# A change to a kernel

A Trainium2 kernel in raw Bass. Each change is traced through the code before it is run; then its result is given, and at the end why.

## The inputs

From the reference program:

~~~python
D_MODEL = 1024
BATCH = 1
SEQ = 512
DEPTH = 2
DEC_BATCH = 8
DEC_SEQ = 16
PAST_LEN = 512
CHUNK = 64
N_EVEN = (DEPTH + 1) // 2
N_ODD = DEPTH // 2
HEAD_DIM = 64
MIX_WIDTH = D_MODEL
FOX_WIDTH = MIX_WIDTH // 2
FOX_HEADS = FOX_WIDTH // HEAD_DIM
RW_WIDTH = MIX_WIDTH - FOX_WIDTH
RW_HEADS = RW_WIDTH // HEAD_DIM
W_LORA = 64
A_LORA = 64
G_LORA = 128
FOX_COLS = 3 * FOX_WIDTH + FOX_HEADS
RW_OFF_W = 3 * RW_WIDTH
RW_OFF_A = RW_OFF_W + W_LORA
RW_OFF_G = RW_OFF_A + A_LORA
RW_COLS = RW_OFF_G + G_LORA
EVEN_IN = FOX_COLS + RW_COLS
Q_BLOCK = 128
GM_CHUNK = 128
GM_GROUPS = 8
GM_WIDTH = D_MODEL
GM_GDIM = GM_WIDTH // GM_GROUPS
D_FF = 2816
FFN_RES_SCALE = 0.5
RMS_EPS = 1e-6
LN_EPS = 1e-5
GN_EPS = 64e-5
kernel_name = 'fox_rwkv7_gmlp_streaming_step'
~~~

The reference program's inputs, by name, type and shape:

~~~text
x_prompt: float32 [1, 512, 1024]
x_sample: float32 [8, 16, 1024]
cache_fox_k: float32 [1, 8, 512, 8, 64]
cache_fox_v: float32 [1, 8, 512, 8, 64]
cache_fox_logf: float32 [1, 8, 512, 8]
state_rwkv: float32 [1, 8, 8, 64, 64]
state_rwkv_shift: float32 [1, 8, 1, 1792]
norm_g: float32 [2, 6, 1024]
ffn_w_in: float32 [2, 2, 1024, 5632]
ffn_w_out: float32 [2, 2, 2816, 1024]
even_w_in: float32 [1, 1024, 3336]
fox_bf: float32 [1, 8]
rw_mu: float32 [1, 1792]
rw_w0: float32 [1, 512]
rw_w2: float32 [1, 64, 512]
rw_a0: float32 [1, 512]
rw_a2: float32 [1, 64, 512]
rw_g2: float32 [1, 128, 512]
rw_kk: float32 [1, 512]
rw_ka: float32 [1, 512]
rw_rk: float32 [1, 8, 64]
rw_ln_g: float32 [1, 512]
rw_ln_b: float32 [1, 512]
even_w_out: float32 [1, 1024, 1024]
gm_w_in: float32 [1, 1024, 2048]
gm_ln_g: float32 [1, 1024]
gm_ln_b: float32 [1, 1024]
gm_w_s: float32 [1, 8, 128, 128]
gm_b_s: float32 [1, 8, 128]
gm_w_out: float32 [1, 1024, 1024]
~~~

## The kernel

This version passes the check below. Parts that the changes do not touch are left out, as marked.

~~~python
import math
from contextlib import ExitStack
import concourse.bass as bass
from concourse import mybir
F32 = mybir.dt.float32
F32R = mybir.dt.float32r
ALU = mybir.AluOpType
ACT = mybir.ActivationFunctionType
AX = mybir.AxisListType.X
P = 128
D = 1024
KD = D // P
# ... lines 13 to 15 left out
TOK = TT * P
HALF = TOK // 2
# ... lines 18 to 36 left out
ATT = {"tri_ones": 512, "tri_streams": P, "causal": P}
def columns(table):
    at, out = 0, {}
    for name, n in table.items():
        out[name] = slice(at, at + n)
# ... lines 42 to 58 left out
RW_ACT = {
    "first": """
        tanh_w+ tanh_g+ kk_sq+ sig_w+ sig_a+ ts0 ts1 p+ p_inv+ gate+ ts2 ts3 log+ inverse+
    """.split(),
    "prompt": """
        tanh_w+ tanh_g+ t_first hi-- b_tok k_tok v_tok a_tok y1a2 y1b2 sig_w+ G y1a3 y1b3 sig_a+
        kk_sq+ gate+ y1a4 y1b4 y_sq- p+ p_inv+ y1a5 y1b5 log+ y_log- y1a6 y1b6 y_inverse- inverse+ W
# ... lines 66 to 115 left out
def build(nc, io):
    ctx = ExitStack()
    with ctx:
        def sb(name, shape, dt=F32):
            return ctx.enter_context(nc.sbuf_tensor(name, shape, dt))
        def sem(name):
            return ctx.enter_context(nc.semaphore(name))
        x = sb("x", [P, TT, D])
        y = sb("y", [P, TT, D])
        act_hi = sb("act_hi", [P, KD, TOK], F32R)
        act_lo = sb("act_lo", [P, KD, TOK], F32R)
        with ExitStack() as gated_stage:
            u_bias = gated_stage.enter_context(nc.sbuf_tensor("u_bias", [P, KD, TOK], F32))
        pair_raw = [sb(f"pair_raw{i}", [P, KD, P]) for i in range(2)]
# ... lines 130 to 146 left out
        ident = sb("ident", [P, P])
# ... lines 148 to 158 left out
        with ExitStack() as even:
            def eb(name, shape, dt=F32):
                return even.enter_context(nc.sbuf_tensor(name, shape, dt))
# ... lines 162 to 165 left out
            with ExitStack() as fox:
                def fb(name, shape, dt=F32):
                    return fox.enter_context(nc.sbuf_tensor(name, shape, dt))
# ... lines 169 to 172 left out
                esum, rsum = fb("esum", [P, 8]), fb("rsum", [P, 8])
# ... lines 174 to 185 left out
            with ExitStack() as wkv:
                def wb(name, shape, dt=F32):
                    return wkv.enter_context(nc.sbuf_tensor(name, shape, dt))
# ... lines 189 to 201 left out
        with ExitStack() as odd:
            def ob(name, shape):
                return odd.enter_context(nc.sbuf_tensor(name, shape, F32))
            u_cols = ob("u_cols", [P, KD, TOK])
            ws, ws_t = ob("ws", [P, KD, P]), ob("ws_t", [P, KD, P])
            ws_new, ws_new_t = ob("ws_new", [P, KD, P]), ob("ws_new_t", [P, KD, P])
            ln_g, ln_b = ob("ln_g", [P, D]), ob("ln_b", [P, D])
            bs, bs_new = ob("bs", [1, KD, P]), ob("bs_new", [1, KD, P])
            ln_stat = ob("ln_stat", [P, 7, TT])
            gain_cols = ob("gain_cols", [P, KD])
        gated = [xn[i].rearrange("p (g t) -> p g t", t=P) for i in range(2)]
        f_rows, c8 = xn_buf[0:FOXH, 0:TOK], xn_buf[0:FOXH, D:D + SEQ]
        c8_memory = nc.dram_tensor("forget_sums", [1, FOXH * SEQ], F32, kind="Internal").ap()
        att = {n: att_const[:, ATT_AT[n]] for n in ATT}
        tri_ones, tri_streams, causal = (att[n] for n in ("tri_ones", "tri_streams", "causal"))
        yflat = y[:, :, :].rearrange("p t d -> p (t d)")
        ktok = yflat[:, 0:TT * FOXW].rearrange("p (t c) -> p t c", c=FOXW)
        last_rows = yflat[0:9, 2560:2560 + 14 * P]
        prev = [norm_buf[:, D * i:D * i + 1 + TOK] for i in range(2)]
# ... lines 221 to 227 stand in the diff
        kt_cache = [pair_raw[i][:, :, :].rearrange("p (a k) c -> p a (k c)", a=2) for i in range(2)]
        prob2, prob_t2 = xn_buf[:, 0:TOK], xn_buf[:, TOK:2 * TOK]
        c_all, out2 = xn_buf[0:NSEQ * FOXH, 2 * TOK:3 * TOK], xn_buf[:, 3 * TOK:3 * TOK + P]
        rwc = {n: rw_const[:, RWC_AT[n]] for n in RWC if "reset" not in n}
        two_heads, eye, stream_rows = (rwc[n] for n in ("two_heads", "eye", "stream_rows"))
        def level_mask(lv):
            return rwc["levels"][:, (lv - 1) * HEAD:lv * HEAD]
        rows_raw = f_all[:, :, :].rearrange("p a b -> p (a b)")
        par_rows, shift_rows = rows_raw[0:42, 0:P], rows_raw[0:NSEQ * 14, P:2 * P]
        mu_shift, mu_rest = c8_buf[:, 0:14 * NSEQ].rearrange("p (i s) -> p i s", s=NSEQ), c8_buf[:, P:P + 14]
        t0, t5, t1, t3, t6, t7, t8 = (yflat[:, 512 * i:512 * i + 512] for i in range(7))
        t2_prompt = yflat[:, 3584:4104].rearrange("p (n c) -> p n c", c=1 + HEAD)
        t2_streams = yflat[:, 4104:4648].rearrange("p (n c) -> p n c", c=1 + NEW)
        prompt_state = state[1]
        gB_even, gK = (norm_buf[:, D * i:D * i + D].rearrange("p (h c) -> p h c", h=8) for i in range(2))
        gB = [gB_even, gB_odd]
        q_inv, t_inv, y1, lt_even = (norm_buf[:, 512 * i:512 * i + 512] for i in range(4, 8))
        lt_m = [lt_even, lt_odd]
        b_tok, k_tok, v_tok, a_tok = (xn_buf[:, 512 * i:512 * i + 512] for i in range(4))
        raw0, raw1 = (pair_raw[i][:, :, :].rearrange("p k c -> p (k c)") for i in range(2))
# ... lines 248 to 253 left out
        ps = ctx.enter_context(nc.psum_tensor("ps", [P, 8, 512], F32))
# ... lines 255 to 267 left out
        s_out = sem("outputs_summed")
        s_evict = sem("outputs_read")
        s_gpost = sem("g_post_loaded")
        s_gpre = sem("g_pre_loaded")
        s_sq = [sem("post_squares"), sem("pre_squares")]
        s_rt = [sem("post_root"), sem("pre_root")]
        s_rc = [sem("post_reciprocal"), sem("pre_reciprocal")]
        s_yg = [sem("y_times_gain_low"), sem("y_times_gain_high")]
        s_bias = sem("root_bias")
        s_xnew = sem("x_updated")
        s_xn = sem("xn_written")
        s_tr = sem("xn_transposed")
        s_ahi = sem("act_hi_written")
        s_alo = sem("act_lo_written")
        s_store, s_rsp = sem("y_stored"), sem("prompt_state_stored")
        s_f_raw, s_f_hi, s_f_split, s_f_mm = (sem(n) for n in ("f_raw_loaded", "f_hi_written", "f_split", "f_products"))
        s_att_const, s_z, s_fa, s_logf = (sem(n) for n in ("att_const_loaded", "f_logits", "f_functions", "logf_done"))
# ... lines 285 to 292 stand in the diff
        s_rwd, s_rwa, s_rwe, s_rwp = (sem(f"rw_{n}_steps") for n in ("dve", "act", "pe", "pool"))
        s_gm, s_ws0, s_wt, s_wt_read = (sem(n) for n in (
            "spatial_loaded", "ws_new_cleared", "spatial_turned", "spatial_read"))
        s_mean, s_vsq, s_vroot, s_vinv, s_offset, s_v, s_v_gain, s_v_new, s_new_v = (sem(n) for n in (
            "v_mean", "v_squares", "v_root", "v_inverse", "v_offset", "v_normalised", "new_v_times_gain", "new_v_done",
            "new_v_stored"))
        s_early, s_ub, s_ug, s_gu = (sem(n) for n in ("early_rows_loaded", "u_times_bias", "u_times_gain", "gain_part"))
        s_spatial, s_gated, s_ghi, s_glo = (sem(n) for n in ("spatial_products", "gated", "gated_hi", "gated_lo"))
        s_f_read, s_fall, s_call, s_callr = (sem(n) for n in (
            "f_rows_copied", "f_all_loaded", "c_all_summed", "c_all_read"))
        s_sel0, s_sel, s_qb0, s_qkn = (sem(n) for n in ("sel_all_cleared", "sel_all_set", "q_blocks_cleared", "qk_new_set"))
        s_kc = [sem(f"k_cache{i}_loaded") for i in range(2)]
        s_vc = [sem(f"v_cache{i}_loaded") for i in range(2)]
        s_tk, s_kta, s_ktd = (sem(n) for n in ("cache_turned", "kt01_read", "kt23_read"))
        s_sc2, s_mn2, s_ex2, s_rs2, s_pt2, s_ptr2 = (sem(n + "2") for n in (
            "scores", "minimum", "exponentials", "row_sum_inverse", "prob_turned", "prob_t_read"))
        s_o2, s_on2, s_ot2, s_oh2, s_ol2 = (sem(n + "2") for n in (
            "products", "products_scaled", "products_turned", "fox_hi", "fox_lo"))
        block = ctx.enter_context(nc.Block())
# ... lines 312 to 317 left out
        def sp_pair(sp, n, src_of):
            for c in range(2):
                sp.wait_ge(s_pair_lo[c], n + 1)
                sp.dma_start(pair_raw[c][:, :, :], src_of(c)).then_inc(s_pair_raw[c], 16)
# ... lines 322 to 335 left out
        def act_split_pair(act, c, n):
            act.wait_ge(s_pair_raw[c], (n + 1) * 16)
            act.wait_ge(s_pair_mm[c], n + 1)
            act.activation(pair_hi[c][:, :, :], pair_raw[c][:, :, :], ACT.Copy).then_inc(s_pair_hi[c], 1)
        def dve_split_pair(dve, c, n):
            dve.wait_ge(s_pair_hi[c], n + 1)
            dve.tensor_tensor(pair_lo[c][:, :, :], pair_raw[c][:, :, :], pair_hi[c][:, :, :].bitcast(F32),
                              ALU.subtract).then_inc(s_pair_lo[c], 1)
# ... lines 344 to 358 left out
        def dve_split_row(dve, i, base):
# ... lines 360 to 364 left out
            dve.tensor_tensor(row_lo[i % n][:, :], raw, row_hi[i % n][:, :].bitcast(F32),
                              ALU.subtract).then_inc(s_row_lo, 1)
        def pe_pair(pe, n):
            for c in range(2):
                pe.wait_ge(s_pair_lo[c], n + 2)
                pe.wait_ge(s_pair_read[c], n + 1)
                for k in range(KD):
                    for w, a in ((pair_hi, act_hi), (pair_hi, act_lo), (pair_lo, act_hi)):
                        for h in range(2):
                            mm = pe.matmul(ps[:, 2 * c + h, 0:HALF], w[c][:, k, :],
                                           a[:, k, h * HALF:(h + 1) * HALF],
                                           start=(k == 0 and w is pair_hi and a is act_hi),
# ... lines 377 to 383 left out
        def pe_first_pair(pe, n, m=None):
            for h in range(2):
                at = HALF if m is None else P * tiles_first(m)
                cols = slice(at, TOK) if h else slice(0, at)
                if m is not None:
                    pe.wait_ge(s_alo, 5 * m + (TT if h else tiles_first(m)))
                for c in range(2):
# ... lines 391 to 393 left out
                    for k in range(KD):
# ... lines 395 to 398 left out
                        for w, a in ((pair_hi, act_hi), (pair_hi, act_lo), (pair_lo, act_hi)):
                            mm = pe.matmul(ps[:, 2 * c + h, 0:cols.stop - cols.start], w[c][:, k, :], a[:, k, cols],
                                           start=(k == 0 and w is pair_hi and a is act_hi),
# ... lines 402 to 536 left out
        def dve_ffn(dve, f):
            for c in range(FF_CHUNKS):
                n0, r0, h0, g0 = ffn_counts(f"ffn{f}", c)
                hb = hid_base(f, c)
                def tile(j, last, m=None):
# ... lines 542 to 553 left out
                    dve.tensor_tensor(halves(hid_lo, j), hid[:, :, :], halves(hid_hi, j).bitcast(F32),
                                      ALU.subtract).then_inc(s_hid_lo, 1)
# ... lines 556 to 569 left out
                def evict(g, t):
# ... lines 571 to 575 left out
                    else:
                        dve.wait_ge(s_evict, g0 * TT + 1)
                        dve.tensor_tensor(dst, dst, ps[:, bank, :], ALU.add).then_inc(s_evict, 1)
# ... lines 579 to 604 left out
        def act_turned(act, m, t):
            act.wait_ge(s_tr, 5 * m + t + 1)
            b = TURN_BANKS[t]
            act.activation(act_hi[:, :, t * P:(t + 1) * P],
# ... lines 609 to 655 left out
        def dve_turned(dve, m, t):
            dve.wait_ge(s_ahi, 5 * m + t + 1)
            b = TURN_BANKS[t]
            cols = slice(t * P, (t + 1) * P)
            dve.tensor_tensor(act_lo[:, :, cols],
                              ps[:, b:b + 2, :].rearrange("p a (k c) -> p (a k) c", c=P),
                              act_hi[:, :, cols].bitcast(F32), ALU.subtract).then_inc(s_alo, 1)
# ... lines 663 to 675 left out
        def dve_norm(dve, m, scale, evict):
            dve.wait_ge(s_sq[0], 10 * (m - 1) + TT)
            dve.tensor_scalar(stat[:, 7, :], stat[:, 0, :], 1 / D / scale ** 2, RMS_EPS / scale ** 2,
                              ALU.mult, ALU.add).then_inc(s_bias, 1)
            dve.wait_ge(s_gpost, 16 * m)
            for s in range(TT):
# ... lines 682 to 695 left out
                dve.scalar_tensor_tensor(out=x[:, s, :], in0=y[:, s, :], scalar=stat[:, 2, s:s + 1],
                                         in1=x[:, s, :], op0=ALU.mult, op1=ALU.add).then_inc(s_xnew, 1)
# ... lines 698 to 708 left out
        def pe_turn(pe, m, t):
# ... lines 710 to 714 left out
            for k in range(KD):
                mm = pe.transpose(ps[:, b + k // 4, k % 4 * P:(k % 4 + 1) * P],
                                  xn[t % 2][:, k * P:(k + 1) * P], ident[:, :])
            mm.then_inc(s_tr, 1)
        def sp_norm_gains(sp, m):
            layer, i = divmod(m, 3)
            if m:
# ... lines 722 to 725 left out
                sp.dma_start(g_post[:, :], io["norm_g"][pl, 2 * pi + 1:2 * pi + 2, :].broadcast_to([P, D]))\
                  .then_inc(s_gpost, 16)
            if m < NORMS:
                if m:
                    sp.wait_ge(s_xn, 5 * m)
                sp.dma_start(g_pre[:, :], io["norm_g"][layer, 2 * i:2 * i + 1, :].broadcast_to([P, D]))\
# ... lines 732 to 735 left out
        def sp_even_in(sp):
# ... lines 737 to 739 left out
            sp.dma_start(bf_all[:, :], io["fox_bf"].broadcast_to([P, FOXH])).then_inc(s_f_raw, 16)
# ... lines 741 to 749 left out
            sp.dma_start(att_const[:, :], io["att_const"]).then_inc(s_att_const, 16)
# ... lines 751 to 758 left out
            for k in range(KD):
# ... lines 760 to 764 left out
                if 2 <= k < 6:
                    pair = slice(2 * SEQ * (k - 2), 2 * SEQ * (k - 1))
                    sp.dma_start(norm_buf[:, pair], c8_memory[:, pair].broadcast_to([P, 2 * SEQ])).then_inc(s_cr, 16)
        def pe_even_in(pe):
# ... lines 769 to 771 left out
            pe.transpose(ps[:, 5, 0:42], par_rows[:, :], ident[0:42, 0:42])
            pe.transpose(ps[:, 5, 128:240], shift_rows[:, :], ident[0:112, 0:112]).then_inc(s_par, 1)
            pe.wait_ge(s_f_split, 1)
            for h in range(2):
                cols = slice(h * HALF, (h + 1) * HALF)
                for k in range(KD):
                    for w, a in ((f_hi, act_hi), (f_hi, act_lo), (f_lo, act_hi)):
                        mm = pe.matmul(ps[0:FOXH, 6 + h, 0:HALF], w[:, k, :], a[:, k, cols],
                                       start=(k == 0 and w is f_hi and a is act_hi),
# ... lines 781 to 785 left out
            for t in range(TT):
                mm = pe.transpose(ps[:, 4, t * FOXH:(t + 1) * FOXH], f_rows[:, t * P:(t + 1) * P],
                                  ident[0:FOXH, 0:FOXH])
# ... lines 789 to 791 left out
            def turn_keys(t):
                if t >= 2:
                    pe.wait_ge(s_kt_read, t - 1)
                for p in range(4):
                    mm = pe.transpose(ps[:, 6 + t % 2, p * P:(p + 1) * P], qk[:, 4 + p, t * P:(t + 1) * P], ident[:, :])
# ... lines 797 to 799 left out
            pe.wait_ge(s_att_const, 16)
# ... lines 801 to 812 left out
            def turn_last(columns):
                for i in columns:
                    mm = pe.transpose(ps[0:9, 1 + i // 4 % 3, i % 4 * P:(i % 4 + 1) * P], last_cols[:, i, :], ident[:, :])
# ... lines 816 to 826 left out
            pe_rows(pe, KD, 1, r0, g0, act_hi, act_lo, beside_rows, pairs_read=n0 + NQK + NRW + 1)
# ... lines 828 to 884 left out
        def dve_even_in(dve):
            n0, r0, g0 = (before("even_in", i) for i in range(3))
            dve.wait_ge(s_f_hi, 1)
            dve.tensor_tensor(f_lo[:, :, :], f_raw[:, :, :], f_hi[:, :, :].bitcast(F32), ALU.subtract)\
# ... lines 889 to 910 left out
            dve.tensor_tensor(logf[:, :, :], ps[:, 4, 0:TT * FOXH].rearrange("p (t h) -> p t h", h=FOXH),
                              bf_all[:, :].rearrange("p (o h) -> p o h", o=1).broadcast_to([P, TT, FOXH]),
                              ALU.add).then_inc(s_z, 1)
# ... lines 914 to 917 left out
            dve.tensor_scalar(mu_rest, par[:, 0:14], -1.0, 1.0, ALU.mult, ALU.add)
            dve.tensor_tensor(mu_shift, ps[:, 5, 128:240].rearrange("p (s i) -> p i s", s=NSEQ),
                              par[:, 0:14].rearrange("p (i o) -> p i o", o=1).broadcast_to([P, 14, NSEQ]),
# ... lines 921 to 924 left out
            dve.scalar_tensor_tensor(out=logf[:, :, :], in0=logf[:, :, :], scalar=0.0, in1=f_tmp[:, :, :],
                                     op0=ALU.min, op1=ALU.subtract).then_inc(s_logf, 1)
# ... lines 927 to 929 left out
            for j in range(NRW):
# ... lines 931 to 941 left out
                for c in range(2):
# ... lines 943 to 947 left out
                    dve.scalar_tensor_tensor(out=halves(rw, i), in0=wide(2 * c), scalar=mu_rest[:, i:i + 1],
                                             in1=prev[c][:, 0:TOK].rearrange("p (a b) -> p a b", a=2),
                                             op0=ALU.mult, op1=ALU.add).then_inc(s_pair_read[c], 1)
# ... lines 951 to 963 left out
                    dve.tensor_copy(last_rows[:, 12 * P:14 * P], ps[0:9, 1, 0:2 * P]).then_inc(s_kt_read, 1)
            for t in (0, 2, 4):
                wait_output(dve, 0, t, KD, r0, g0)
                dve.tensor_copy(vtok[:, t, :], ps[:, EVEN_BANKS[t], :]).then_inc(s_evict, 1)
        def sp_even_outputs(sp):
            sp.wait_ge(s_evict, (before("even_in", 2) + 1) * TT + 1)
            store(sp, io["fv_p"][0, 0].rearrange("(t p) h d -> p t (h d)", p=P), vtok[:, 0:4, :])
            store(sp, io["fv_s"][0].rearrange("s t h d -> (s t) (h d)"), vtok[:, 4, :])
            sp.wait_ge(s_kt_read, TT)
            store(sp, io["fk_p"][0, 0].rearrange("(t p) h d -> p t (h d)", p=P), ktok[:, 0:4, :])
            store(sp, io["fk_s"][0].rearrange("s t h d -> (s t) (h d)"), ktok[:, 4, :])
            sp.wait_ge(s_kt_read, TT + 2)
            store(sp, io["rsh_p"][0, 0], last_rows[0:1, :])
            store(sp, io["rsh_s"][0].rearrange("s o c -> (s o) c"), last_rows[1:9, :])
            sp.wait_ge(s_logf, 1)
            store(sp, io["fl_p"][0, 0].rearrange("(t p) h -> p t h", p=P), logf[:, 0:4, :])
            store(sp, io["fl_s"][0].rearrange("s t h -> (s t) h"), logf[:, 4, :])
# ... lines 981 to 1017 stand in the diff
                        dve.wait_ge(s_pt, 2 * (n - 1))
                    dve.tensor_tensor_reduce(out=prob[n % 2][h][:, 0:kl], in0=ps[:, b + h, 0:kl],
# ... lines 1020 to 1053 stand in the diff
                if n >= 2:
                    pe.wait_ge(s_bs, 2 * n - 2)
# ... lines 1056 to 1074 stand in the diff
                pe.wait_ge(s_pta, n + 1)
                pe.wait_ge(s_ptd, n + 1)
                if n >= 2:
                    pe.wait_ge(s_ol, n - 1)
                for k in range(qt + 1):
                    for h in range(2):
                        mm = pe.matmul(ps[64 * h:64 * h + 64, 6 + n % 2, 0:P],
                                       vtok[:, k, p * P + 64 * h:p * P + 64 * h + 64],
                                       prob_t[h][:, k * P:(k + 1) * P], start=(k == 0), stop=(k == qt))
                mm.then_inc(s_o, 1)
# ... lines 1085 to 1093 stand in the diff
                    turn(n)
        flat = ps[:, :, :].rearrange("p b c -> p (b c)")
        def sp_streams(sp):
            sp.wait_ge(s_par, 1)
            for b in range(NSEQ):
                sp.dma_start(f_all[:, :, FOXH * b:FOXH * b + FOXH],
                             io["cache_fox_logf"][0, b].rearrange("(t p) h -> p t h", p=P)).then_inc(s_fall, 16)
            sp.wait_ge(s_store, sum(stores))
            sp.dma_start(new_mask, io["new_mask"].rearrange("p (b c) -> p b c", c=P)).then_inc(s_att_const, 16)
            for b in range(NSEQ):
                slot = b % 2
                if b == 1:
                    sp.wait_ge(s_ol, PSTEPS)
                if b == 2:
                    sp_rwkv_loads(sp)
                if b >= 2:
                    sp.wait_ge(s_tk, 2 * (b - 1))
                sp.dma_start(k_cache[slot], io["cache_fox_k"][0, b].rearrange("(t p) h d -> p t (h d)", p=P))\
# ... lines 1112 to 1116 left out
        def pe_streams(pe):
            def keys(b):
# ... lines 1119 to 1122 left out
                for p in range(4):
# ... lines 1124 to 1127 left out
                    for k in range(4):
                        mm = pe.transpose(ps[:, p, k * P:(k + 1) * P], k_cache[b % 2][:, k, p * P:(p + 1) * P],
                                          ident[:, :])
                    if p % 2:
                        mm.then_inc(s_tk, 1)
            def forgets():
                pe.wait_ge(s_fall, 16 * NSEQ)
                rows = slice(0, NSEQ * FOXH)
# ... lines 1136 to 1142 left out
            def scores(b):
                pe.wait_ge(s_kta, b + 1)
                pe.wait_ge(s_ktd, b + 1)
                for p in range(4):
                    pe.matmul(ps[32 * p:32 * p + 32, 4, :], q_blocks[:, b, p, :], kt_cache[p // 2][:, p % 2, :],
                              start=True, stop=False, skip_group_check=True)
                for p in range(4):
                    pe.matmul(ps[32 * p:32 * p + 32, 5, 0:P], q_blocks[:, b, p, :], k_new[:, p, :],
                              start=True, stop=False, skip_group_check=True)
                pe.matmul(ps[:, 4, :], sel_all[:, b, :], c_all[:, 0:SEQ], start=False, stop=True, skip_group_check=True)
                pe.matmul(ps[:, 5, 0:P], sel_all[:, b, :], c_all[:, SEQ:TOK], start=False, stop=False,
                          skip_group_check=True)
                pe.matmul(ps[:, 5, 0:P], ident[:, :], new_mask[:, b, :], start=False, stop=True,
                          skip_group_check=True).then_inc(s_sc2, 1)
            def turn(b):
# ... lines 1158 to 1161 left out
                for k in range(5):
                    mm = pe.transpose(flat[:, 6 * 512 + k * P:6 * 512 + (k + 1) * P], prob2[:, k * P:(k + 1) * P],
                                      ident[:, :])
# ... lines 1165 to 1174 left out
            def turn_out(b):
                pe.wait_ge(s_on2, b + 1)
                pe.transpose(ps[:, 7, P:2 * P], out2, ident[:, :]).then_inc(s_ot2, 1)
            pe.wait_ge(s_ol, PSTEPS)
            pe.wait_ge(s_att_const, 32)
# ... lines 1180 to 1184 left out
            scores(0)
            for b in range(NSEQ):
# ... lines 1187 to 1191 left out
                if b + 1 < NSEQ:
                    scores(b + 1)
# ... lines 1194 to 1199 left out
        def act_streams(act):
# ... lines 1201 to 1211 left out
            def turned(b):
                act.wait_ge(s_pt2, b + 1)
                if b:
                    act.wait_ge(s_o2, b)
                act.activation(prob_t2[:, :], flat[:, 6 * 512:6 * 512 + TOK], ACT.Copy).then_inc(s_ptr2, 1)
            def outputs(b):
                act.wait_ge(s_ot2, b + 1)
                act.activation(diagonal(act_hi, 0, b), products(0), ACT.Copy)
                act.activation(diagonal(act_hi, 1, b), products(1), ACT.Copy).then_inc(s_oh2, 1)
# ... lines 1221 to 1224 left out
            for b in range(NSEQ):
                if b:
                    outputs(b - 1)
                if b + 1 < NSEQ:
                    keys(b + 1)
                turned(b)
                if b + 1 < NSEQ:
                    soft(b + 1)
            outputs(NSEQ - 1)
        def dve_streams(dve):
# ... lines 1235 to 1244 left out
            def scaled(b):
# ... lines 1246 to 1249 left out
                dve.tensor_scalar(out2, ps[:, 3, 0:P], rsum[:, 0:1], None, ALU.mult).then_inc(s_on2, 1)
            def total(b):
# ... lines 1252 to 1254 left out
                dve.reciprocal(rsum[:, 0:1], esum[:, 0:1]).then_inc(s_rs2, 1)
            def outputs(b):
                dve.wait_ge(s_oh2, b + 1)
                for h in range(2):
                    ins = dve.tensor_tensor(diagonal(act_lo, h, b), products(h), diagonal(act_hi, h, b).bitcast(F32),
                                            ALU.subtract)
                ins.then_inc(s_ol2, 1)
# ... lines 1262 to 1264 left out
            for b in range(NSEQ):
                if b:
                    outputs(b - 1)
# ... lines 1268 to 1273 left out
            outputs(NSEQ - 1)
# ... lines 1275 to 1281 left out
        def pool_streams(pool):
# ... lines 1283 to 1286 left out
            for h in range(2):
                rows = slice(64 * h, 64 * h + 64)
# ... lines 1289 to 1293 left out
            pool.tensor_copy(logf_all[:, :].rearrange("p (b h) -> p b h", b=NSEQ),
                             logf[:, 4:5, :].broadcast_to([P, NSEQ, FOXH]))
# ... lines 1296 to 1298 left out
        def stretch(v, n, c):
            return v.rearrange("p (k o) -> p k o", o=1).broadcast_to([P, n, c])
        def same(v, n):
            return v.rearrange("p (o c) -> p o c", o=1).broadcast_to([P, n, v.shape[-1]])
        def head(j, h):
            return slice(P * j + HEAD * h, P * j + HEAD * h + HEAD)
        def part(n):
            return slice(HEAD * n, HEAD * n + HEAD)
        def columns_of(X):
            return slice(P * X, P * X + P)
# ... lines 1309 to 1395 left out
        def act_inverse(act, X, step):
            act.wait_ge(s_rwa, A["log", X])
            step(act.activation(t7, t7, ACT.Exp, scale=-0.5), "inverse+")
        def dve_kkr(dve, X, step):
            step(dve.tensor_tensor(F4(t6), mixed(X, 4, 8), stretch(p_kk, 4, P), ALU.mult), "kkr+")
        def dve_sig_g(dve, X, step):
            dve.wait_ge(s_rwa, A["tanh_g", X])
            step(dve.tensor_scalar(sig_g[:, :], sig_g[:, :], 0.5, 0.5, ALU.mult, ALU.add), "sig_g+")
        def dve_scan(dve, X, step):
            dve.wait_ge(s_rwa, A["sig_w", X])
            step(dve.tensor_scalar(t0, t0, DECAY, DECAY, ALU.mult, ALU.add), "e+")
            dve.wait_ge(s_rwd, V["e", X])
            step(dve.tensor_tensor_scan(t1, reset_s if X == LAST else reset_p, t0, 0.0, ALU.mult, ALU.add), "scan+")
        def dve_kmod(dve, X, step):
# ... lines 1410 to 1412 left out
            step(dve.scalar_tensor_tensor(out=F4(t8), in0=F4(t5), scalar=-1.0, in1=stretch(p_ka, 4, P),
                                          op0=ALU.add, op1=ALU.mult), "ka+")
            dve.wait_ge(s_rwd, V["ka", X])
            step(dve.scalar_tensor_tensor(out=F4(t8), in0=F4(t8), scalar=1.0, in1=mixed(X, 4, 8),
                                          op0=ALU.add, op1=ALU.mult), "kmod+")
# ... lines 1418 to 1430 left out
        def dve_abar(dve, X, step):
            t2, n = decays(X)
            dve.wait_ge(s_rwa, A["inverse", X])
# ... lines 1434 to 1438 left out
        def dve_bhat(dve, X, step):
            step(dve.scalar_tensor_tensor(out=t6, in0=t5, scalar=1.0, in1=t6, op0=ALU.add, op1=ALU.mult), "kka+")
# ... lines 1441 to 1450 left out
        def pe_lora_wa(pe, X, step):
# ... lines 1452 to 1454 left out
            for p in range(4):
                c = slice(p * P, (p + 1) * P)
# ... lines 1457 to 1459 left out
        def pe_lora_g(pe, X, step):
# ... lines 1461 to 1463 left out
            for p in range(4):
                c = slice(p * P, (p + 1) * P)
# ... lines 1466 to 1474 left out
        def pe_bonus(pe, X, step):
            pe.wait_ge(s_rwd, V["floor", X])
            pe.wait_ge(s_rwp, L["rk", X])
            for p in range(4):
                c = slice(p * P, (p + 1) * P)
                mm = pe.matmul(ps[:, 7, c], thrk[:, p, :], t9[:, c], start=True, stop=True)
            step(mm, "bonus+")
        def pe_states_turn(pe, j, step):
            pe.wait_ge(s_st, 16 * 8)
            for s in range(NSEQ):
                for h in range(2):
                    mm = pe.matmul(ps[part(h), j, part(s)], state_raw[part(h), j, s, :], ident[part(h), part(h)],
# ... lines 1487 to 1553 left out
        def pe_grams_and_turns(pe, X, step):
            def turn(src, bank):
                for p in range(4):
                    mm = pe.transpose(ps[:, bank, p * P:(p + 1) * P], src[:, p, :], ident[:, :])
                return mm
            pe.wait_ge(s_rwd, V["q_unit", X])
            for hh in range(8):
                for c in range(2):
                    mm = pe.matmul(ps[part(c), 2, part(hh)], q_inv[part(c), part(hh)], ident[part(c), part(c)],
# ... lines 1563 to 1722 left out
        def pe_rwkv_streams(pe):
# ... lines 1724 to 1728 left out
            for j, h, hh in each_head():
                mm = pe.matmul(ps[part(h), 5, part(j)], state[0][part(h), part(j)], ident[part(h), part(h)],
# ... lines 1731 to 1755 left out
            for j, h, hh in each_head():
                for c in range(2):
                    mm = pe.matmul(ps[part(c), h, part(j)], F4(u_state)[part(h), j, part(c)], ident[part(h), part(h)],
# ... lines 1759 to 1771 left out
            def rows(k, tiles=range(TT)):
                pe.wait_ge(s_row_lo, r0 + k + 3)
                for t in tiles:
                    row_products(pe, KD, r0, act_hi, act_lo, 0, k, t)
# ... lines 1776 to 1795 left out
            def state_turn(j):
                pe.wait_ge(s_rwd, V[f"s{j}", X])
                for s in range(NSEQ):
                    for h in range(2):
                        mm = pe.matmul(ps[part(h), SO_BANK[j], part(s)], streams_state[part(h), j, s, :],
                                       ident[part(h), part(h)], start=True, stop=True)
# ... lines 1802 to 1867 left out
        def act_y_hi(act, X, step, name):
            act.wait_ge(s_rwd, V["y_gate", X])
            step(act.activation(act_hi[:, 4:8, columns_of(X)], F4(centred(X)[0]), ACT.Copy), name)
# ... lines 1871 to 1952 left out
        def dve_q(dve, X, step):
# ... lines 1954 to 1956 left out
            step(dve.tensor_tensor(H8(q_inv), H8(q_inv), same(eye, 8), ALU.add), "q_unit+")
# ... lines 1958 to 1962 left out
        def dve_tn(dve, X, step, lv):
# ... lines 1964 to 1968 left out
            step(dve.tensor_tensor(t_inv, t_inv, ps[:, 2, :], ALU.add), f"tn{lv}")
        def dve_qn(dve, X, step, lv):
            dve.wait_ge(s_rwe, E[f"qn{lv}", X])
            dve.wait_ge(s_rwd, V["q_unit" if lv == 2 else f"qn{lv - 1}", X])
            step(dve.tensor_tensor(q_inv, q_inv, ps[:, 3, :], ALU.add), f"qn{lv}")
        def dve_yc(dve, X, step, bank, name):
# ... lines 1975 to 1978 left out
            step(dve.scalar_tensor_tensor(out=centred(X)[0], in0=ps[:, bank, :], scalar=-1 / HEAD, in1=y_t,
                                          op0=ALU.mult, op1=ALU.add), name)
# ... lines 1981 to 1984 left out
        def dve_y_bonus(dve, X, step, name):
            dve.wait_ge(s_rwa, A["y_affine", X])
            dve.wait_ge(s_rwd, V["bonus", X])
            step(dve.tensor_tensor(centred(X)[0], centred(X)[0], bonus[X % 3][:, :], ALU.add), name)
# ... lines 1989 to 1991 left out
        def dve_lo(dve, X, step, name):
            dve.wait_ge(s_rwd, V["y_gate", X])
            dve.wait_ge(s_rwa, A["hi", X])
            step(dve.tensor_tensor(act_lo[:, 4:8, columns_of(X)], F4(centred(X)[0]), act_hi[:, 4:8, columns_of(X)].bitcast(F32),
                                   ALU.subtract), name)
# ... lines 1997 to 1999 left out
        def dve_state(dve, X, step, c):
# ... lines 2001 to 2006 left out
            step(dve.tensor_tensor(new, old, ps[:, 4 + c, 0:256], ALU.add), f"sadd{c}")
            dve.wait_ge(s_rwd, V[f"sadd{c}", X])
            step(dve.tensor_tensor(F4(new), F4(new), p_end[X % 2][:, 0:8].rearrange("p (j c) -> p j c", c=2)
                                   [:, :, c:c + 1].broadcast_to([P, 4, HEAD]), ALU.mult), f"s{c}")
# ... lines 2011 to 2048 left out
        def dve_rwkv_streams(dve):
# ... lines 2050 to 2068 left out
            step(dve.tensor_tensor(F4(y_t).rearrange("p j (c t) -> p c j t", c=2),
                                   F4(y_state).rearrange("p j (c t) -> p c j t", c=2),
                                   ps[:, 6:8, 0:256].rearrange("p c (j t) -> p c j t", j=4), ALU.add), "yt")
# ... lines 2072 to 2074 left out
            def state_add(j):
                S = streams_state[:, j, :, :]
                dve.wait_ge(s_rwe, E[f"su{j}", X])
                step(dve.tensor_tensor(S.rearrange("p (c q) v -> p c q v", c=2), S.rearrange("p (c q) v -> p c q v", c=2),
                                       ps[:, 2:4, 0:256].rearrange("p c (q v) -> p c q v", q=4), ALU.add), f"sadd{j}")
                dve.wait_ge(s_rwd, V[f"sadd{j}", X])
                step(dve.tensor_tensor(S, S, p_end[X % 2][:, NSEQ * j:NSEQ * j + NSEQ]
                                       .rearrange("p (s o) -> p s o", o=1).broadcast_to([P, NSEQ, HEAD]), ALU.mult),
# ... lines 2083 to 2115 left out
        def over_streams(a, n):
            return a.rearrange("p (h o v) -> p h o v", h=n, o=1).broadcast_to([P, n, 4, HEAD])
        def streams_mask(n):
            return stream_rows.rearrange("p (o s u) -> p o s u", o=1, u=1).broadcast_to([P, n, 4, HEAD])
# ... lines 2120 to 2134 left out
        def pool_rwkv_streams(pool):
# ... lines 2136 to 2139 left out
            for h in range(2):
                ins = pool.tensor_tensor(spread_v[:, 4 * h:4 * h + 4, :, :],
                                         v_tok.rearrange("p (j h v) -> p j h v", j=4, h=2)[:, :, h:h + 1, :]
                                         .broadcast_to([P, 4, 4, HEAD]), streams_mask(4), ALU.mult)
# ... lines 2144 to 2155 left out
        def pe_mixer_out(pe, stage, m, first=0):
            pe_rows(pe, KD, OUT_N, before(stage, 1), before(stage, 2), act_hi, act_lo, lambda k: None, m, first)
# ... lines 2158 to 2192 left out
        def sp_gmlp(sp):
# ... lines 2194 to 2200 left out
            for b in range(NSEQ):
                at = slice(NEW * b, NEW * b + NEW)
# ... lines 2203 to 2206 left out
            sp.dma_start(ln_g[:, :], io["gm_ln_g"].broadcast_to([P, D])).then_inc(s_gm, 16)
            sp.dma_start(ln_b[:, :], io["gm_ln_b"].broadcast_to([P, D])).then_inc(s_gm, 16)
# ... lines 2209 to 2236 left out
        def pe_gmlp(pe):
# ... lines 2238 to 2242 left out
            def turn_spatial(w, bank, groups):
                for n, g in enumerate(groups):
                    mm = pe.transpose(ps[:, bank + n // 4, n % 4 * P:(n % 4 + 1) * P], w[:, g, :], ident[:, :])
# ... lines 2246 to 2283 left out
            def v_products(g, k, t):
                row_products(pe, KD, r0, act_hi, act_lo, g, k, t)
# ... lines 2286 to 2310 left out
            def head(rows, t):
                pe.wait_ge(s_glo, t + 1)
                for k in rows:
                    if t == 0:
                        pe.wait_ge(s_row_lo, r1 + k + 3)
                    row_products(pe, KD, r1, act_hi, act_lo, 0, k, t)
# ... lines 2317 to 2330 left out
        def act_gmlp(act):
# ... lines 2332 to 2372 left out
            def hi(t):
                act.wait_ge(s_gated, t + 1)
                act.activation(act_hi[:, :, t * P:(t + 1) * P], gated[t % 2], ACT.Copy).then_inc(s_ghi, 1)
# ... lines 2376 to 2407 left out
        def dve_gmlp(dve):
# ... lines 2409 to 2436 left out
            for i, bank in enumerate((2, 3)):
                bias = ps[:, bank, :].rearrange("p (g n t) -> p g n t", g=4, n=1).broadcast_to([P, 4, TT - 1, P])
# ... lines 2439 to 2447 left out
            for t in range(TT):
                cols = slice(t * P, (t + 1) * P)
                dve.tensor_tensor(u_cols[:, :, cols], u_cols[:, :, cols], stretch(gain_cols[:, :], KD, P), ALU.mult)\
# ... lines 2451 to 2453 left out
            def mean(t):
                dve.wait_ge(s_evict, (g0 + 1) * TT + t + 2)
                dve.tensor_scalar(ln_stat[:, 2, t:t + 1], ln_stat[:, 0, t:t + 1], ln_stat[:, 1, t:t + 1], -1 / D,
                                  ALU.add, ALU.mult).then_inc(s_mean, 1)
            def inverse(n, tiles):
                at = slice(tiles[0], tiles[-1] + 1)
                dve.wait_ge(s_vroot, n + 1)
                dve.reciprocal(ln_stat[:, 5, at], ln_stat[:, 4, at]).then_inc(s_vinv, 1)
                dve.wait_ge(s_mean, tiles[-1] + 1)
                dve.wait_ge(s_vinv, n + 1)
                dve.tensor_tensor(ln_stat[:, 6, at], ln_stat[:, 2, at], ln_stat[:, 5, at], ALU.mult).then_inc(s_offset, 1)
            def times_u(t):
                cols = slice(t * P, (t + 1) * P)
# ... lines 2467 to 2470 left out
                dve.tensor_tensor(gated[t % 2], u_cols[:, :, cols],
                                  flat[:, SPATIAL_BANK[t] * 512:SPATIAL_BANK[t] * 512 + 1024]
                                  .rearrange("p (g t) -> p g t", g=GROUPS), ALU.mult).then_inc(s_gu, 1)
            def plus_bias(t):
                cols = slice(t * P, (t + 1) * P)
                dve.wait_ge(s_gu, t + 1)
                dve.tensor_tensor(gated[t % 2], gated[t % 2], u_bias[:, :, cols], ALU.add).then_inc(s_gated, 1)
            def lo(t):
                cols = slice(t * P, (t + 1) * P)
                dve.wait_ge(s_ghi, t + 1)
                dve.tensor_tensor(act_lo[:, :, cols], gated[t % 2], act_hi[:, :, cols].bitcast(F32),
                                  ALU.subtract).then_inc(s_glo, 1)
            for t in FIRST:
                mean(t)
            inverse(0, FIRST)
# ... lines 2486 to 2494 left out
            inverse(1, SECOND)
# ... lines 2496 to 2512 left out
            dve.tensor_tensor(v_new, v_new, ln_b[:, :], ALU.add).then_inc(s_v_new, 1)
# ... lines 2514 to 2517 left out
        @block.sync
# ... lines 2519 to 2543 left out
            for t in range(TT):
                sp.wait_ge(s_xnew, 5 * (NORMS - 1) + t + 1)
                if t < TT - 1:
                    store(sp, io["y_prompt"][0, t * P:(t + 1) * P, :], x[:, t, :])
                else:
                    store(sp, io["y_sample"].rearrange("s t d -> (s t) d"), x[:, t, :])
            sp.wait_ge(s_store, sum(stores))
        @block.gpsimd
        def _(pool):
            pool.memset(ident[:, :], 0.0).then_inc(s_const, 1)
            pool.memset(eps[:, 0:1], RMS_EPS).then_inc(s_const, 1)
            pool.memset(eps[:, 2:3], GN_EPS)
            pool.memset(eps[:, 3:4], LN_EPS)
            pool.memset(ones[:, :], 1.0)
            pool.memset(eps[:, 1:2], 0.0).then_inc(s_const, 1)
            pool.wait_ge(s_const, 3)
            pool.affine_select(out=ident[:, :], in_=ident[:, :], compare_op=ALU.not_equal, fill=1.0,
                               base=0, pattern=[[-1, P]], channel_multiplier=1).then_inc(s_const, 1)
# ... lines 2562 to 2567 stand in the diff
            pool_rwkv_streams(pool)
            for m in (2, 3, 4):
                pool_norm(pool, m)
            pool.wait_ge(s_xnew, 5 * 4)
            pool.memset(ws_new[:, :, :], 0.0).then_inc(s_ws0, 1)
            pool_norm(pool, 5)
            pool_norm(pool, 6)
        @block.scalar
        def _(act):
            act.sem_inc(s_pair_read[0], 1)
            act_first_norm(act)
            act_ffn(act, 0, 1)
            act_norm(act, 1, 0.5, 4)
            act_even_in(act)
            act_prompt(act)
            act_streams(act)
            act_rwkv_first(act)
            for X in range(4):
# ... lines 2586 to 2598 left out
        @block.vector
# ... lines 2600 to 2621 left out
        @block.tensor
# ... lines 2623 to 2649 left out
def att_constants():
# ... lines 2651 to 2655 left out
    c[:, ATT_AT["causal"]] = np.where(t <= s, 0, 1e30)
    new = [np.where((t // NEW == b) & (t % NEW <= s % NEW), 0, 1e30) for b in range(NSEQ)]
    return c, np.concatenate(new, 1).astype(np.float32)
def rw_constants():
# ... lines 2660 to 2662 left out
    for name, chunk in (("tril_p", HEAD), ("tril_s", NEW)):
        block = s // chunk == t // chunk
        c[:, RWC_AT[name]] = np.concatenate([block & (s < t), block & (s <= t)], 1)
# ... lines 2666 to 2695 left out
~~~

## The check

Each version is built for the chip and then run in the instruction-level simulator with its race detector on. The run must end, and the outputs must be finite and agree with the reference within bounds. A version can fail by a data race, a semaphore race, a deadlock, NaN or inf, wrong values, a read of memory that it has not written, or a refusal by the build. The simulator fills memory that was never written with NaN and refuses most reads of bytes that still belong to an earlier tile. The race detector takes semaphore waits and drains, with what follows from them, as order. Queue order serves between TensorE's matmuls and transposes, except in the row-tile case below; on another engine it does not order a compute instruction's write after an earlier compute instruction's read, whatever the distance. It also counts as data races, when nothing orders them, two engines on one PSUM bank and 32-partition quadrant, reads included; two matmuls from different row tiles of one tiling mode into one bank and quadrant; and two Pool instructions in which different Q7 cores both read or both write the same 16 partitions, the cores being counted from each operand's start partition. A wait on an engine's compute instruction covers its earlier compute instructions. Most reads of SBUF or PSUM bytes last written under another tensor's name are refused, padding included.

## Change 1, to the kernel above

~~~diff
--- before.py
+++ after.py
@@ -221,7 +221,6 @@
         c_rows = norm_buf[:, :].rearrange("p (h c) -> p h c", c=SEQ)
         prob = [[xn_buf[:, 1024 * i + 512 * h:1024 * i + 512 * h + 512] for h in range(2)] for i in range(2)]
         prob_t = [pair_raw[h][:, 0:4, :].rearrange("p k c -> p (k c)") for h in range(2)]
-        sum_diag = [pair_raw[0][:, 4 + 2 * i:6 + 2 * i, :] for i in range(2)]
         new_mask = yflat[:, 4096:5120].rearrange("p (b c) -> p b c", c=P)
         k_cache, v_cache = ([buf[:, 2048 * i:2048 * i + 2048].rearrange("p (a c) -> p a c", c=FOXW)
                              for buf in (yflat, norm_buf)] for i in range(2))
@@ -285,8 +284,9 @@
         s_last, s_kt, s_kt_read = (sem(n) for n in ("last_cols_copied", "k_turned", "k_read"))
         s_mu0, s_mu, s_mx = sem("prev_zeroed"), sem("mu_rest_set"), [sem(f"prev{i}_scaled") for i in range(2)]
         s_c, s_c8, s_c8_stored, s_cr = (sem(n) for n in ("c_summed", "c8_copied", "c8_stored", "c_rows_loaded"))
-        s_sc, s_bs, s_ex, s_rs, s_dg = (sem(n) for n in (
-            "scores", "scores_with_bias", "exponentials", "row_sum_inverse", "sum_diagonals"))
+        s_sc, s_bs, s_ex, s_rs, s_mask, s_nd, s_np = (sem(n) for n in (
+            "scores", "scores_with_bias", "exponentials", "row_sum_inverse", "diagonal_masked", "first_head_normalised",
+            "second_head_normalised"))
         s_pt, s_pta, s_ptd, s_o, s_oh, s_ol = (sem(n) for n in (
             "prob_turned", "prob_t_by_act", "prob_t_by_dve", "fox_out", "fox_hi", "fox_lo"))
         s_rwc, s_parl, s_par, s_st = (sem(n) for n in ("rw_loaded", "rw_rows_loaded", "rw_parameters", "states_loaded"))
@@ -981,37 +981,37 @@
         PSTEPS = 16
         def pstep(n):
             p, qt = divmod(n, 4)
-            return p, qt, (qt + 1) * P, 2 - 2 * (n % 2)
+            return p, 3 - qt, (4 - qt) * P, 2 - 2 * (n % 2)
         def act_prompt(act):
             def exponentials(n):
                 p, qt, kl, b = pstep(n)
                 for h in range(2):
                     act.wait_ge(s_bs, 2 * n + h + 1)
                     if n >= 2:
-                        act.wait_ge(s_dg, n - 1)
+                        act.wait_ge(s_rs, n - 1)
                     act.activation(prob[n % 2][h][:, 0:kl], prob[n % 2][h][:, 0:kl], ACT.Exp,
                                    bias=nmax[:, b + h:b + h + 1], scale=-1.0,
                                    accum_out=esum[:, b + h:b + h + 1]).then_inc(s_ex, 1)
             exponentials(0)
+            exponentials(1)
             for n in range(PSTEPS + 1):
                 if n >= 1:
                     p, qt, kl, b = pstep(n - 1)
                     act.wait_ge(s_o, n)
                     act.activation(act_hi[:, p, qt * P:(qt + 1) * P], ps[:, 6 + (n - 1) % 2, 0:P], ACT.Copy)\
                        .then_inc(s_oh, 1)
-                if n + 1 < PSTEPS:
-                    exponentials(n + 1)
                 if n < PSTEPS:
                     p, qt, kl, b = pstep(n)
                     act.wait_ge(s_pt, 2 * n + 1)
                     if n >= 1:
                         act.wait_ge(s_o, n)
                     act.activation(prob_t[0][:, 0:kl], ps[:, 4, 0:kl], ACT.Copy).then_inc(s_pta, 1)
+                if n + 2 < PSTEPS:
+                    exponentials(n + 2)
         def dve_prompt(dve):
             def biased(n):
                 p, qt, kl, b = pstep(n)
-                if n % 4 == 0:
-                    dve.wait_ge(s_cr, 16 * (p + 1))
+                dve.wait_ge(s_mask, n + 1)
                 for h in range(2):
                     dve.wait_ge(s_sc, 2 * n + h + 1)
                     if n >= 2:
@@ -1020,34 +1020,66 @@
                                              in1=c_rows[:, 2 * p + h, 0:kl], scale=1.0, scalar=3e38,
                                              op0=ALU.add, op1=ALU.min,
                                              accum_out=nmax[:, b + h:b + h + 1]).then_inc(s_bs, 1)
-            def diagonals(n):
+            def inverse(n):
                 b = pstep(n)[3]
                 dve.wait_ge(s_ex, 2 * n + 2)
+                if n >= 2:
+                    dve.wait_ge(s_nd, n - 1)
+                    dve.wait_ge(s_np, n - 1)
                 dve.reciprocal(rsum[:, b:b + 2], esum[:, b:b + 2]).then_inc(s_rs, 1)
+            def normalised(n):
+                p, qt, kl, b = pstep(n)
                 dve.wait_ge(s_rs, n + 1)
-                dve.tensor_tensor(sum_diag[n % 2], ident[:, :].rearrange("p (o c) -> p o c", o=1)
-                                  .broadcast_to([P, 2, P]),
-                                  rsum[:, b:b + 2].rearrange("p (h o) -> p h o", o=1).broadcast_to([P, 2, P]),
-                                  ALU.mult).then_inc(s_dg, 1)
+                dve.tensor_scalar(prob[n % 2][0][:, 0:kl], prob[n % 2][0][:, 0:kl], rsum[:, b:b + 1], None, ALU.mult)\
+                   .then_inc(s_nd, 1)
+            def turned(n):
+                p, qt, kl, b = pstep(n)
+                dve.wait_ge(s_pt, 2 * n + 2)
+                if n >= 1:
+                    dve.wait_ge(s_o, n)
+                dve.tensor_copy(prob_t[1][:, 0:kl], ps[:, 5, 0:kl]).then_inc(s_ptd, 1)
+            def outputs(n):
+                p, qt, kl, b = pstep(n)
+                cols = slice(qt * P, (qt + 1) * P)
+                dve.wait_ge(s_oh, n + 1)
+                dve.tensor_tensor(act_lo[:, p, cols], ps[:, 6 + n % 2, 0:P], act_hi[:, p, cols].bitcast(F32),
+                                  ALU.subtract).then_inc(s_ol, 1)
             biased(0)
-            diagonals(0)
+            inverse(0)
+            normalised(0)
+            biased(1)
+            inverse(1)
             for n in range(PSTEPS + 1):
+                if n < PSTEPS:
+                    turned(n)
                 if n + 1 < PSTEPS:
-                    biased(n + 1)
+                    normalised(n + 1)
+                if n + 2 < PSTEPS:
+                    biased(n + 2)
                 if n >= 1:
-                    p, qt, kl, b = pstep(n - 1)
-                    cols = slice(qt * P, (qt + 1) * P)
-                    dve.wait_ge(s_oh, n)
-                    dve.tensor_tensor(act_lo[:, p, cols], ps[:, 6 + (n - 1) % 2, 0:P],
-                                      act_hi[:, p, cols].bitcast(F32), ALU.subtract).then_inc(s_ol, 1)
-                if n < PSTEPS:
-                    p, qt, kl, b = pstep(n)
-                    dve.wait_ge(s_pt, 2 * n + 2)
-                    if n >= 1:
-                        dve.wait_ge(s_o, n)
-                    dve.tensor_copy(prob_t[1][:, 0:kl], ps[:, 5, 0:kl]).then_inc(s_ptd, 1)
+                    outputs(n - 1)
+                if n + 2 < PSTEPS:
+                    inverse(n + 2)
+        def pool_prompt(pool):
+            def mask(n):
+                p, qt, kl, b = pstep(n)
+                if n % 4:
+                    pool.wait_ge(s_bs, 2 * n)
+                block = c_rows[:, 2 * p:2 * p + 2, qt * P:kl]
+                pool.tensor_tensor(block, block, causal.rearrange("p (o c) -> p o c", o=1).broadcast_to([P, 2, P]),
+                                   ALU.add).then_inc(s_mask, 1)
+            def normalised(n):
+                p, qt, kl, b = pstep(n)
+                pool.wait_ge(s_rs, n + 1)
+                pool.tensor_scalar(prob[n % 2][1][:, 0:kl], prob[n % 2][1][:, 0:kl], rsum[:, b + 1:b + 2], None, ALU.mult)\
+                    .then_inc(s_np, 1)
+            pool.wait_ge(s_att_const, 16)
+            pool.wait_ge(s_cr, 16 * 4)
+            mask(0)
+            for n in range(PSTEPS):
                 if n + 1 < PSTEPS:
-                    diagonals(n + 1)
+                    mask(n + 1)
+                normalised(n)
         def pe_prompt(pe):
             def scores(n):
                 p, qt, kl, b = pstep(n)
@@ -1056,19 +1088,16 @@
                 for h in range(2):
                     rows = slice(64 * h, 64 * h + 64)
                     pe.matmul(ps[:, b + h, 0:kl], qk[rows, p, qt * P:(qt + 1) * P], qk[rows, 4 + p, 0:kl],
-                              start=True, stop=False)
-                for h in range(2):
-                    pe.matmul(ps[:, b + h, qt * P:kl], ident[:, :], causal, start=False, stop=True)\
-                      .then_inc(s_sc, 1)
+                              start=True, stop=True).then_inc(s_sc, 1)
             def turn(n):
                 p, qt, kl, b = pstep(n)
-                pe.wait_ge(s_dg, n + 1)
                 for h in range(2):
+                    pe.wait_ge(s_np if h else s_nd, n + 1)
                     if n:
                         pe.wait_ge(s_ptd if h else s_pta, n)
                     for k in range(qt + 1):
-                        mm = pe.matmul(ps[:, 4 + h, k * P:(k + 1) * P], prob[n % 2][h][:, k * P:(k + 1) * P],
-                                       sum_diag[n % 2][:, h, :], start=True, stop=True)
+                        mm = pe.transpose(ps[:, 4 + h, k * P:(k + 1) * P], prob[n % 2][h][:, k * P:(k + 1) * P],
+                                          ident[:, :])
                     mm.then_inc(s_pt, 1)
             def outputs(n):
                 p, qt, kl, b = pstep(n)
@@ -1085,9 +1114,10 @@
             pe.wait_ge(s_kt_read, TT + 2)
             scores(0)
             pe.wait_ge(s_evict, (before("even_in", 2) + 1) * TT + 1)
+            scores(1)
             for n in range(PSTEPS + 1):
-                if n + 1 < PSTEPS:
-                    scores(n + 1)
+                if n + 2 < PSTEPS:
+                    scores(n + 2)
                 if n >= 1:
                     outputs(n - 1)
                 if n < PSTEPS:
@@ -2562,6 +2592,7 @@
             pool_norm(pool, 1)
             pool_fox_setup(pool)
             pool_streams(pool)
+            pool_prompt(pool)
             pool_rwkv_first(pool)
             for X in range(4):
                 pool_rwkv_tile(pool, X)
~~~

### Trace

1. Hunks in order.
- `sum_diag` (a view of `pair_raw[0]`) goes.
- `s_dg` goes; `s_mask`, `s_nd`, `s_np` come, net two more semaphores.
- `pstep` now returns `3 - qt, (4 - qt) * P`.
- `act_prompt` runs two exponentials ahead and waits on `s_rs`.
- `dve_prompt` waits on `s_mask`. It gains `inverse`, `normalised`, `turned`, `outputs`.
- `pool_prompt` is new. It adds `causal` into `c_rows` and scales `prob[n % 2][1]`.
- `pe_prompt` drops the causal matmul, turns with `pe.transpose`, and scores two ahead in banks 2,3 / 0,1.
- Pool calls `pool_prompt` after `pool_streams`.

2. Step shapes. n=0 gives p=0, qt=3, kl=512, b=2. n=1 gives qt=2, kl=384, b=0. n=3 gives qt=0, kl=128. n=4 gives p=1, qt=3. n=15 gives p=3, qt=0, kl=128, b=0. `for k in range(qt + 1)` uses the returned qt, so it covers kl/128 blocks. All 16 (p, qt) pairs are still visited once.

3. Does the mask in `c_rows` spoil later steps? mask(0) adds `causal` to columns 384:512 of heads 0 and 1. Step 1 reads 0:384 and masks 256:384. With descending qt, a masked block is never read again, so each value is score + c + (0 or 1e30), as before. The old matmul `ident` by `causal` put the same `causal` (query on the partition) into columns `qt * P:kl`. Values agree.

4. Mask against readers. mask(1) writes 256:384, which biased(0) reads. `if n % 4: pool.wait_ge(s_bs, 2 * n)` asks for 2, and biased(0) leaves `s_bs` at 2. mask(4) has no such wait, but it touches heads 2,3 while biased(3) reads heads 0,1, so the bytes are disjoint. The DMA fill is covered by `pool.wait_ge(s_cr, 16 * 4)`, the full count of four DMAs. DVE lost its `s_cr` wait; `dve.wait_ge(s_mask, n + 1)` replaces it through Pool.

5. `pool.wait_ge(s_att_const, 16)`: could the later `new_mask` DMA fill this count? That DMA follows `sp.wait_ge(s_store, sum(stores))`. Its later stores follow `s_kt_read`, whose full count comes after PE work beyond `pe.wait_ge(s_att_const, 16)`. The first DMA had therefore landed before the second was issued, and 16 always means the first.

6. The wider first step: biased(0) now writes `xn_buf` 0:1024 entirely and biased(1) starts at 1024. `f_rows` sits in 0:640 and `c8` in 1024:1536. The `s_cr` loads come from the DRAM copy of `c8`, and `s_sc` covers earlier PE transposes of `f_rows`. Both orders reach DVE before its write. scores(0) reads all keys; PE has already waited on `s_kt_read`, TT + 2, and its key turns read those columns earlier. Banks 2 and 3 were also used whole-bank by the old scores(0), and banks 0 and 1 still come after the `s_evict` wait.

7. `prob` reuse. biased(2) overwrites `prob[0]` after `s_pt` reaches 2, that is after turn(0), which itself waited on `s_nd` 1 and `s_np` 1. So DVE's and Pool's in-place scaling of step 0 is finished. Exponentials(2) follow `s_bs` 5 and 6. Pool's normalised(2) follows `s_rs` 3, which follows `s_ex` 6. Closed for both heads.

8. Small columns. exponentials(n) writes `esum` after `s_rs` n-1, so inverse(n-2) has read it. inverse(n) rewrites `rsum` after `s_nd` and `s_np` n-1, so both scalings of step n-2 have read it. `nmax` of step n-2 was read before `s_ex` 2n-2, which lies behind `s_pt` 2n-2 through `s_rs` and `s_nd`. The DVE read-after-write on `rsum` is closed by `dve.wait_ge(s_rs, n + 1)`, the kind of wait the Trainium skill's VectorE page calls for, since the DRAIN gives no visibility.

9. PE banks. turn(n) h=0 writes bank 4 after `s_pta` n; h=1 writes bank 5 after `s_ptd` n. scores(n) waits `s_bs` 2n-2, so biased(n-2) has read that pair of banks. Scores from rows 0:64 go to bank b and from 64:128 to b+1, so the two row tiles never share a bank. One matmul of 512 fp32 columns fills exactly one bank, legal by the Trainium skill's PSUM page. With `start=True, stop=True` there is no accumulation left to break. `outputs` in banks 6 and 7 keeps `s_ol` n-1.

10. Deadlock, first trips. DVE: biased(0) needs `s_mask` 1 and `s_sc` 2; inverse(0) needs `s_ex` 2; normalised(0) sets `s_nd` 1. Pool's mask(1) needs `s_bs` 2; its normalised(0) sets `s_np` 1. DVE biased(1) needs `s_mask` 2 and `s_sc` 4, from scores(1) in the preamble. PE trip 0: scores(2) needs `s_bs` 2, and turn(0) has both heads. ACT copies on `s_pt` 1, then exponentials(2) needs `s_bs` 6 and `s_rs` 1. DVE turned(0) on `s_pt` 2, normalised(1), biased(2) with `s_mask` 3 from Pool trip 1 (needs `s_bs` 4), then inverse(2).

11. Middle trip n=7: PE scores(9) needs `s_bs` 16, from biased(7) in DVE trip 5; outputs(6) needs `s_pta` 7, `s_ptd` 7, `s_ol` 6, and DVE outputs(5) came in trip 6. turn(7) needs `s_nd` 8 (DVE trip 6) and `s_np` 8 (Pool after mask(8), which is unguarded). Last: inverse(15) is issued in DVE trip 13, normalised(15) in 14, turned(15) in 15, outputs(15) in 16. Pool's final trip skips the mask. No cycle appears.

12. After the prompt: streams reuse `rsum[:, 0:1]`, `xn_buf`, `norm_buf` and `pair_raw`. DVE turned(15) waited `s_pt` 32, behind `s_nd` 16 and `s_np` 16. The SP load into `norm_buf` waits `s_ol` 16, behind all masks. Closed.

13. Operands. Pool reads and writes only SBUF, never PSUM, and all its prompt operands start at partition 0, so each Q7 core keeps its own 16. The fp32 `pe.transpose` with `ident` matches the existing key turns. `prob_t[0]` in `pair_raw[0]` is written after turn(0), later than every pair split.

14. Open: the waits inside `pool_streams` and the place of `logf_all` are left out. A wait there on the prompt's end would block mask(0). The printed part copies `logf`, ready before the prompt. Nothing printed shows such a wait.

15. No fault is found on the printed lines. The riskiest new access is Pool's in-place add on `c_rows` beside DVE's reads, closed by `pool.wait_ge(s_bs, 2 * n)` and the descending qt. A pass is expected, with the unseen head of `pool_streams` as the remaining doubt.

Verdict before the run: it passes the check (chance of passing: 80 in 100).

### Result

The version passed the check. It also gave the right result on a Trainium2 chip.

## Why change 1 passed

A near version failed with a semaphore race:

~~~text
SemaphoreRace: Pool (I-1042) waits for semaphore $161 c_rows_loaded >= 16, which can be met by SP (I-296) (incremented it to 16) and also by SP (I-302) (incremented it to 48): on hardware the wait may pass after either.
~~~

From that version to this one:

~~~diff
--- before.py
+++ after.py
@@ -1066,6 +1066,4 @@
                 if n % 4:
                     pool.wait_ge(s_bs, 2 * n)
-                else:
-                    pool.wait_ge(s_cr, 16 * (p + 1))
                 block = c_rows[:, 2 * p:2 * p + 2, qt * P:kl]
                 pool.tensor_tensor(block, block, causal.rearrange("p (o c) -> p o c", o=1).broadcast_to([P, 2, P]),
@@ -1077,4 +1075,5 @@
                     .then_inc(s_np, 1)
             pool.wait_ge(s_att_const, 16)
+            pool.wait_ge(s_cr, 16 * 4)
             mask(0)
             for n in range(PSTEPS):
~~~

The place most easily broken is Pool's in-place add of `causal` into `c_rows`. Those bytes arrive by four DMAs in the loop's `2 <= k < 6` trips, each adding 16 to `s_cr`. This version waits once, `pool.wait_ge(s_cr, 16 * 4)`, before `mask(0)`. 64 is the sum of all four increments, so no subset can meet it. `dve.wait_ge(s_mask, n + 1)` then carries the order to DVE.

The near version waited in `mask` with `pool.wait_ge(s_cr, 16 * (p + 1))`. For p=0 that is 16. The message says it can be met by SP I-296 (to 16) and also by SP I-302 (to 48). The rule is in the message and on the Trainium skill's DMA page: with several DMAs in flight on one semaphore, engine completions of later ones can fill an earlier count. On a chip the first block could then be stale; not run.

The kernel before the change had DVE wait on the same partial counts and passed. The printed lines do not show what ordered those waits.

The other risk, masking a block still being read, is closed by `pool.wait_ge(s_bs, 2 * n)` and by the descending qt. At `n % 4 == 0` the heads are new ones.

The trace in hindsight. The forecast was right. Step 4 decided it: "the full count of four DMAs", with step 3 on the descending blocks. Step 6 is false in "Banks 2 and 3 were also used whole-bank by the old scores(0)": the old step 0 had kl = 128, so it wrote 128 of 512 columns in each. Step 11 is false in "`s_ol` 6": outputs(6) waits for n - 1 = 5, set by DVE outputs(4) in trip 5. Neither changes the verdict. Step 14 rested on left-out lines of `pool_streams`; the pass settles that nothing there blocks `mask(0)`.

To carry over. When a wait on a semaphore shared by several DMAs moves to another engine, check whether that engine is already ordered after the increments it counts, and if not, whether each increment that its count leaves out is ordered after the wait or after the increments it counts; where neither holds, a partial count such as 16 of 64 names no particular DMA.
